# Final MLP stage: when the deferred low-half splits are issued around the last down-projection

A Trainium2 kernel in Tile, reviewed for correctness before it was run.

## The reference

~~~python
import math
import jax, jax.numpy as jnp
from jax import lax
import numpy as np
D_MODEL = 1024
BATCH = 1
SEQ = 256
DEPTH = 1
DEC_BATCH = 1
DEC_SEQ = 256
PAST_LEN = 128
HEAD_DIM = 64
N_HEADS_A = 8
N_KV_A = 2
WIN_A = 128
DILATED_GROUPS = ((128, 1), (512, 4), (2048, 16))
HB_PER_GROUP = 4
N_HEADS_B = HB_PER_GROUP * len(DILATED_GROUPS)
N_HEADS_M = 4
HEAD_DIM_M = 128
N_MEM = 256
D_FF = 4 * D_MODEL
NUM_BUCKETS = 32
MAX_DIST = 1024
N_BIAS_HEADS = N_HEADS_A + N_HEADS_B
EPS = 1e-6
NEG = -1e30
W_A = N_HEADS_A * HEAD_DIM
W_KV_A = N_KV_A * HEAD_DIM
W_B = N_HEADS_B * HEAD_DIM
W_B_OUT = HB_PER_GROUP * HEAD_DIM
W_M = N_HEADS_M * HEAD_DIM_M
IN_SPLITS = (W_A, W_KV_A, W_KV_A, W_B, W_B, W_B, W_M, D_MODEL, D_MODEL, D_MODEL)
N_IN = sum(IN_SPLITS)
kernel_name = "hybrid_gated_local_dilated_memory_encoder"
def t5_bucket(rel):
    half = NUM_BUCKETS // 2
    ret = (rel > 0).astype(np.int32) * half
    n = np.abs(rel)
    max_exact = half // 2
    large = max_exact + (np.log(np.maximum(n, 1) / max_exact) / np.log(MAX_DIST / max_exact)
                         * (half - max_exact)).astype(np.int32)
    large = np.minimum(large, half - 1)
    return (ret + np.where(n < max_exact, n, large)).astype(np.int32)
def rms_norm(x, g):
    xf = x.astype(jnp.float32)
    y = xf * lax.rsqrt(jnp.mean(xf * xf, axis=-1, keepdims=True) + EPS)
    return (y * g.astype(jnp.float32)).astype(x.dtype)
def banded_attention(q, k, v, bias_off, half, sink):
    B_, L, H, Dh = q.shape
    G = k.shape[2]
    R = H // G
    W = half
    nb = -(-L // W)
    Lp = nb * W
    pad = Lp - L
    qb = jnp.pad(q, ((0, 0), (0, pad), (0, 0), (0, 0))).reshape(B_, nb, W, G, R, Dh)
    def key_blocks(t):
        tp = jnp.pad(t, ((0, 0), (W, pad + W), (0, 0), (0, 0))).reshape(B_, nb + 2, W, G, Dh)
        return jnp.concatenate([tp[:, :-2], tp[:, 1:-1], tp[:, 2:]], axis=2)
    kb = key_blocks(k)
    vb = key_blocks(v)
    valid = np.pad(np.ones(L, bool), (W, pad + W)).reshape(nb + 2, W)
    valid = np.concatenate([valid[:-2], valid[1:-1], valid[2:]], axis=1)
    off = np.arange(3 * W)[None, :] - W - np.arange(W)[:, None]
    mask = (np.abs(off) <= W)[None] & valid[:, None, :]
    bias = bias_off[:, np.clip(off + W, 0, 2 * W)].astype(jnp.float32).reshape(G, R, W, 3 * W)
    s = jnp.einsum('bnqgrd,bnkgd->bngrqk', qb, kb,
                   preferred_element_type=jnp.float32) * (Dh ** -0.5) + bias
    s = jnp.where(mask[None, :, None, None], s, NEG)
    m = jnp.max(s, axis=-1)
    if sink is not None:
        sk = sink.astype(jnp.float32).reshape(G, R)[None, None, :, :, None]
        m = jnp.maximum(m, sk)
    p = jnp.exp(s - m[..., None])
    den = jnp.sum(p, axis=-1)
    if sink is not None:
        den = den + jnp.exp(sk - m)
    out = jnp.einsum('bngrqk,bnkgd->bnqgrd', p, vb.astype(jnp.float32))
    out = out / jnp.moveaxis(den, -1, 2)[..., None]
    out = out.reshape(B_, Lp, H, Dh)[:, :L].astype(q.dtype)
    lse = jnp.moveaxis(m + jnp.log(den), -1, 2).reshape(B_, Lp, H)[:, :L]
    return out, lse
def dilated_attention(q, k, v, rel_bias):
    B_, S, _, Dh = q.shape
    outs, lses = [], []
    for g, (win, dil) in enumerate(DILATED_GROUPS):
        hs = slice(g * HB_PER_GROUP, (g + 1) * HB_PER_GROUP)
        half = win // (2 * dil)
        Ld = S // dil
        def strided(t):
            return (t[:, :, hs].reshape(B_, Ld, dil, HB_PER_GROUP, Dh)
                    .transpose(0, 2, 1, 3, 4).reshape(B_ * dil, Ld, HB_PER_GROUP, Dh))
        cols = N_HEADS_A + g * HB_PER_GROUP
        rel = dil * np.arange(-half, half + 1)
        bias_off = rel_bias[t5_bucket(rel)][:, cols:cols + HB_PER_GROUP].T
        o, l = banded_attention(strided(q), strided(k), strided(v), bias_off, half, None)
        o = o.reshape(B_, dil, Ld, HB_PER_GROUP, Dh).transpose(0, 2, 1, 3, 4).reshape(B_, S, HB_PER_GROUP, Dh)
        l = l.reshape(B_, dil, Ld, HB_PER_GROUP).transpose(0, 2, 1, 3).reshape(B_, S, HB_PER_GROUP)
        outs.append(o)
        lses.append(l)
    w = jax.nn.softmax(jnp.stack(lses), axis=0)
    out = jnp.sum(w[..., None] * jnp.stack(outs).astype(jnp.float32), axis=0)
    return out.astype(q.dtype)
def memory_attention(q, mk, mv):
    s = jnp.einsum('bshd,bmhd->bhsm', q, mk, preferred_element_type=jnp.float32) * (q.shape[-1] ** -0.5)
    p = jax.nn.softmax(s, axis=-1)
    return jnp.einsum('bhsm,bmhd->bshd', p, mv.astype(jnp.float32)).astype(q.dtype)
def encoder_layer(x, mem, rel_bias, norm1_g, w_in, mem_norm_g, w_mem_kv, sink_logit,
                  w_branch_a, w_branch_b, w_branch_m, w_out, norm2_g, w_up, w_down):
    B_, S, _ = x.shape
    h = rms_norm(x, norm1_g)
    proj = h @ w_in
    qa, ka, va, qb, kb, vb, qm, ga, gb, gm = jnp.split(
        proj, [int(c) for c in np.cumsum(IN_SPLITS)[:-1]], axis=-1)
    bias_a = rel_bias[t5_bucket(np.arange(-WIN_A, WIN_A + 1))][:, :N_HEADS_A].T
    oa, _ = banded_attention(qa.reshape(B_, S, N_HEADS_A, HEAD_DIM),
                             ka.reshape(B_, S, N_KV_A, HEAD_DIM),
                             va.reshape(B_, S, N_KV_A, HEAD_DIM), bias_a, WIN_A, sink_logit)
    ob = dilated_attention(qb.reshape(B_, S, N_HEADS_B, HEAD_DIM),
                           kb.reshape(B_, S, N_HEADS_B, HEAD_DIM),
                           vb.reshape(B_, S, N_HEADS_B, HEAD_DIM), rel_bias)
    mkv = rms_norm(mem, mem_norm_g) @ w_mem_kv
    mk, mv = jnp.split(mkv, 2, axis=-1)
    Mn = mem.shape[1]
    om = memory_attention(qm.reshape(B_, S, N_HEADS_M, HEAD_DIM_M),
                          mk.reshape(B_, Mn, N_HEADS_M, HEAD_DIM_M),
                          mv.reshape(B_, Mn, N_HEADS_M, HEAD_DIM_M))
    merged = (jax.nn.sigmoid(ga) * (oa.reshape(B_, S, W_A) @ w_branch_a)
              + jax.nn.sigmoid(gb) * (ob.reshape(B_, S, W_B_OUT) @ w_branch_b)
              + jax.nn.sigmoid(gm) * (om.reshape(B_, S, W_M) @ w_branch_m))
    x = x + merged @ w_out
    h2 = rms_norm(x, norm2_g)
    x = x + jnp.square(jax.nn.relu(h2 @ w_up)) @ w_down
    return x
def trunk(x, mem, rel_bias, norm1_g, w_in, mem_norm_g, w_mem_kv, sink_logit,
          w_branch_a, w_branch_b, w_branch_m, w_out, norm2_g, w_up, w_down, final_norm_g):
    for layer in range(DEPTH):
        x = encoder_layer(x, mem, rel_bias, norm1_g[layer], w_in[layer], mem_norm_g[layer],
                          w_mem_kv[layer], sink_logit[layer], w_branch_a[layer], w_branch_b[layer],
                          w_branch_m[layer], w_out[layer], norm2_g[layer], w_up[layer], w_down[layer])
    return rms_norm(x, final_norm_g)
def setup_inputs(seed: int = 0) -> dict:
    key = jax.random.key(seed)
    ks = jax.random.split(key, 20)
    f32 = jnp.float32
    def dense(k, shape):
        return jax.random.normal(k, shape, f32) * (shape[-2] ** -0.5)
    def gain(k, shape):
        return 1.0 + 0.1 * jax.random.normal(k, shape, f32)
    return {
        "x_prompt": jax.random.normal(ks[0], (BATCH, SEQ, D_MODEL), f32),
        "x_sample": jax.random.normal(ks[1], (DEC_BATCH, DEC_SEQ, D_MODEL), f32),
        "mem_prompt": jax.random.normal(ks[2], (BATCH, N_MEM, D_MODEL), f32),
        "mem_sample": jax.random.normal(ks[3], (DEC_BATCH, N_MEM, D_MODEL), f32),
        "rel_bias": 0.5 * jax.random.normal(ks[4], (NUM_BUCKETS, N_BIAS_HEADS), f32),
        "norm1_g": gain(ks[5], (DEPTH, D_MODEL)),
        "w_in": dense(ks[6], (DEPTH, D_MODEL, N_IN)),
        "mem_norm_g": gain(ks[7], (DEPTH, D_MODEL)),
        "w_mem_kv": dense(ks[8], (DEPTH, D_MODEL, 2 * W_M)),
        "sink_logit": 0.5 * jax.random.normal(ks[9], (DEPTH, N_HEADS_A), f32),
        "w_branch_a": dense(ks[10], (DEPTH, W_A, D_MODEL)),
        "w_branch_b": dense(ks[11], (DEPTH, W_B_OUT, D_MODEL)),
        "w_branch_m": dense(ks[12], (DEPTH, W_M, D_MODEL)),
        "w_out": dense(ks[13], (DEPTH, D_MODEL, D_MODEL)),
        "norm2_g": gain(ks[14], (DEPTH, D_MODEL)),
        "w_up": dense(ks[15], (DEPTH, D_MODEL, D_FF)),
        "w_down": dense(ks[16], (DEPTH, D_FF, D_MODEL)),
        "final_norm_g": gain(ks[17], (D_MODEL,)),
    }
def reference(x_prompt, x_sample, mem_prompt, mem_sample, rel_bias, norm1_g, w_in, mem_norm_g,
              w_mem_kv, sink_logit, w_branch_a, w_branch_b, w_branch_m, w_out, norm2_g, w_up,
              w_down, final_norm_g):
    y_prompt = trunk(x_prompt, mem_prompt, rel_bias, norm1_g, w_in, mem_norm_g, w_mem_kv, sink_logit,
                     w_branch_a, w_branch_b, w_branch_m, w_out, norm2_g, w_up, w_down, final_norm_g)
    y_sample = trunk(x_sample, mem_sample, rel_bias, norm1_g, w_in, mem_norm_g, w_mem_kv, sink_logit,
                     w_branch_a, w_branch_b, w_branch_m, w_out, norm2_g, w_up, w_down, final_norm_g)
    return (y_prompt, y_sample)
_drawn_inputs = setup_inputs
def setup_inputs(seed=0):
    import zlib
    import numpy as np
    out = dict(_drawn_inputs(seed))
    spreads = {}
    factors = {'mem_norm_g': 6.249, 'sink_logit': 42.251, 'rel_bias': 3.676}
    for name, (base, spread) in spreads.items():
        noise = np.random.default_rng([zlib.crc32(name.encode()), seed]).standard_normal(out[name].shape)
        drawn = base * np.exp(spread * noise) if base else spread * noise
        out[name] = __import__('jax').numpy.asarray(drawn.astype(out[name].dtype))
    for name, factor in factors.items():
        out[name] = (out[name] * factor).astype(out[name].dtype)
    return out
~~~

## The kernel before

This version read memory that it had not written, or went out of bounds:

~~~text
RuntimeError: Attempt to read data for sbuf tensor f1247_6822 (id: 958) accessed memory that's potentially conflicting with
  - f1203_6605 (line 74, id: 922)
~~~

~~~python
import math
from contextlib import ExitStack
import numpy as np
import concourse.bass as bass
import concourse.tile as tile
from concourse import mybir
from concourse._compat import with_exitstack
F32 = mybir.dt.float32
F32R = mybir.dt.float32r
AF = mybir.ActivationFunctionType
ALU = mybir.AluOpType
AX = mybir.AxisListType
P = 128
D = 1024
KD = D // P
T = 512
NT = T // P
S = 256
EPS = 1e-6
NEG = -1e30
DIL = 4
NH_A, NH_B = 8, 4
NPH = 2 * DIL - 1
PH = 128
HD, HD_M = 64, 128
def _t5_bucket(rel):
    half = 16
    ret = (rel > 0).astype(np.int32) * half
    n = np.abs(rel)
    max_exact = half // 2
    large = max_exact + (np.log(np.maximum(n, 1) / max_exact) / np.log(1024 / max_exact)
                         * (half - max_exact)).astype(np.int32)
    large = np.minimum(large, half - 1)
    return (ret + np.where(n < max_exact, n, large)).astype(np.int32)
def _constants():
    n = np.arange(PH) - 63
    off = DIL * n[None, :] + np.arange(NPH)[:, None] - (DIL - 1)
    oh = np.zeros((36, NPH, PH), np.float32)
    b = _t5_bucket(off)
    for i in range(32):
        oh[i] = b == i
    oh[32] = np.abs(off) > 128
    oh[33] = np.abs(off) > 64
    oh[34] = 0.0
    oh[35] = off % 16 != 0
    neg = np.zeros((4, 20), np.float32)
    for kind, (h0, n) in enumerate(((0, 8), (8, 4), (12, 4), (16, 4))):
        neg[kind, h0:h0 + n] = NEG
    return oh, neg
class InOrder:
    def __init__(self, tc, engine):
        self.tc, self.engine = tc, engine
    def __getattr__(self, name):
        method = getattr(self.engine, name)
        def call(*args, **kw):
            return self.tc.keep_in_program_order(method(*args, **kw))
        return call
@with_exitstack
def encoder_kernel(ctx: ExitStack, tc: tile.TileContext, a: dict, out: bass.AP):
    nc = tc.nc
    V, A, E = (InOrder(tc, e) for e in (nc.vector, nc.scalar, nc.tensor))
    G, SP = nc.gpsimd, nc.sync
    sb = ctx.enter_context(tc.tile_pool(name="sb", bufs=1))
    ps = ctx.enter_context(tc.tile_pool(name="ps", bufs=8, space=bass.MemoryType.PSUM))
    dr = ctx.enter_context(tc.tile_pool(name="dr", bufs=1, space=bass.MemoryType.DRAM))
    stages = ExitStack()
    at = [stages.enter_context(tc.tile_pool(name="at", bufs=1))]
    ctx.callback(stages.close)
    cnt = [0]
    def nm(s):
        cnt[0] += 1
        return f"{s}{cnt[0]}"
    def s4(s="s"):
        return sb.tile([P, 2, T], F32R, tag="s4", name=nm(s), bufs=21)
    def h2(s="h", dt=F32):
        return sb.tile([P, T], dt, tag="h2", name=nm(s), bufs=20)
    def bank(s="ps"):
        return ps.tile([P, 512], F32, tag="ps", name=nm(s))
    def const(s, shape, dt=F32):
        return sb.tile(shape, dt, name=s, tag=s, bufs=1)
    def small(s, n, bufs=6):
        return sb.tile([P, n], F32, tag=s, name=nm(s), bufs=bufs)
    def f(x):
        return x.bitcast(F32)
    def wide(s):
        return at[0].tile([P, 512], F32, tag="bias", name=nm(s), bufs=3, padded_shape=[P, 768])
    PHS = ((0, 4), (4, NPH))
    oh = [wide("oh") for _ in PHS]
    ones = const("ones", [P, P])
    V.memset(ones, 1.0)
    gains = const("gains", [P, 3, KD])
    SP.dma_start(gains, a["gains"])
    ident = const("ident", [P, P])
    tab = const("tab", [36, 20])
    sink = const("sink", [P, NH_A])
    mhalf = const("mhalf", [P, NT])
    V.memset(mhalf, -0.5)
    def load_consts():
        SP.dma_start(ident, a["ident"])
        SP.dma_start(tab[0:32], a["rel_bias"])
        SP.dma_start(tab[32:36], a["neg"])
        SP.dma_start(sink, bass.AP(tensor=a["sink"].tensor, offset=a["sink"].offset, ap=[[0, P], [1, NH_A]]))
        for (f0, f1), o in zip(PHS, oh):
            SP.dma_start(o[0:36, :(f1 - f0) * PH], a["onehot"][:, f0 * PH:f1 * PH])
    p = bank("warm")
    for i in range(12):
        E.matmul(p[:, :P], ones, ones, start=True, stop=True)
    units = []
    def unit(fn, *srcs):
        units.append((fn, srcs))
    def raw_tile():
        return sb.tile([P, 1024], F32, tag="raw", name=nm("raw"), bufs=2)
    def w_tile():
        return sb.tile([P, 1024], F32R, tag="w", name=nm("w"), bufs=10)
    sub = [V]
    def halves(raw, hi, lo, c):
        A.activation(hi[:, c], raw[:, c], AF.Copy)
        sub[0].tensor_tensor(lo[:, c], raw[:, c], f(hi[:, c]), op=ALU.subtract)
    def chunk(src, n=1024):
        raw, hi, lo = raw_tile(), w_tile(), w_tile()
        SP.dma_start(raw[:, :n], src)
        halves(raw, hi, lo, slice(0, n))
        return hi, lo
    ahead = [1]
    lows = []
    def lower(keep=0):
        for fn in lows[:len(lows) - keep]:
            fn()
        del lows[:len(lows) - keep]
    def run():
        need = [(i, s) for i, (_, srcs) in enumerate(units) for s in srcs]
        got, at = [[] for _ in units], 0
        done = 0
        for i, (fn, srcs) in enumerate(units):
            done += len(srcs)
            for fetch in (True, False):
                while at < min(len(need), done + (0 if fetch else ahead[0])):
                    u, s = need[at]
                    got[u].append(s[0]() if callable(s[0]) else chunk(*s))
                    at += 1
                if fetch:
                    lower()
                    fn(*got[i])
    def mm3(o, wh, wl, xh, xl, first, last, more=False):
        E.matmul(o, wh, xh, start=first, stop=False, skip_group_check=more)
        E.matmul(o, wh, xl, start=False, stop=False, skip_group_check=more)
        E.matmul(o, wl, xh, start=False, stop=last, skip_group_check=more)
    def fm(w, X, o):
        n = len(X)
        for k in range(n):
            c = slice(k * P, (k + 1) * P)
            mm3(o, w[0][:, c], w[1][:, c], X[k][:, 0], X[k][:, 1], k == 0, k == n - 1)
    def tm(X, srcs, n, after):
        kk = KD // len(srcs)
        banks = []
        def step(w, i, ts=range(NT)):
            if i == 0:
                banks.extend(bank() for _ in range(NT))
            for t in ts:
                for j in range(kk):
                    k = i * kk + j
                    c = slice(t * P, (t + 1) * P)
                    wc = slice(j * n, (j + 1) * n)
                    mm3(banks[t][:, :n], X[k][:, 0, c], X[k][:, 1, c], w[0][:, wc], w[1][:, wc],
                        k == 0, k == KD - 1)
                if i == len(srcs) - 1:
                    after(t, banks[t][:, :n])
        return [(lambda w, ts=range(NT), i=i: step(w, i, ts), (src, kk * n)) for i, src in enumerate(srcs)]
    def two(src, hi, lo, scale=None):
        A.activation(hi, src, AF.Copy, scale=1.0 if scale is None else scale)
        if scale is None:
            V.tensor_tensor(lo, src, f(hi), op=ALU.subtract)
        else:
            V.scalar_tensor_tensor(lo, src, scale, f(hi), op0=ALU.mult, op1=ALU.subtract)
    def square(accs, r, k, keep=False):
        q = h2("sq") if keep else r
        A.activation(q, r, AF.Square)
        if k < 2:
            accs.append(q)
        else:
            (G, V)[k % 2].tensor_tensor(accs[k % 2], accs[k % 2], q, op=ALU.add)
    def rstd_of(accs, name):
        p = bank()
        for t in range(NT):
            for i in range(2):
                E.matmul(p[:, t:t + 1], accs[i][:, t * P:(t + 1) * P], ones[:, 0:1], start=(i == 0), stop=(i == 1))
        ms = const(name + "ms", [P, NT])
        V.tensor_scalar(ms, p[:, :NT], 1.0 / D, EPS, op0=ALU.mult, op1=ALU.add)
        rp = const(name + "rp", [P, NT])
        G.tensor_tensor(rp, ms, mhalf, op=ALU.pow)
        dg = h2(name + "d")
        V.tensor_tensor(dg.rearrange("p (t c) -> p t c", c=P),
                        ident.unsqueeze(1).to_broadcast([P, NT, P]),
                        rp.unsqueeze(2).to_broadcast([P, NT, P]), op=ALU.mult)
        return rp, dg
    def rows_of(dg):
        p = bank()
        E.matmul(p, ones, dg, start=True, stop=True)
        rf = h2("rf")
        A.activation(rf, p, AF.Copy)
        return rf
    XM, RM, RX, X = [], [], [], []
    MK, MV, mr, pk, xs = [], [], [], [], []
    later = []
    def mem_load(*ks):
        for k in ks:
            r = h2("mr")
            SP.dma_start(r, a["memT"][:, k])
            RM.append(r)
    def mem_split(*ks):
        for k in ks:
            x = s4("m")
            A.activation(x[:, 0], RM[k], AF.Copy, scale=gains[:, 1, k:k + 1])
            V.scalar_tensor_tensor(x[:, 1], RM[k], gains[:, 1, k:k + 1], f(x[:, 0]), op0=ALU.mult,
                                   op1=ALU.subtract)
            XM.append(x)
    def mem_k(w, i, j):
        k = 2 * i + j
        if k == 0:
            pk.extend(bank() for _ in range(4))
        x = XM[k]
        if k == 0:
            for n, (i, xi) in enumerate(((0, 0), (1, 0), (0, 1))):
                for h in range(4):
                    E.matmul(pk[h], w[i][:, h * P:(h + 1) * P], x[:, xi], start=(n == 0), stop=False)
            return
        for h in range(4):
            c = slice(j * 512 + h * P, j * 512 + (h + 1) * P)
            mm3(pk[h], w[0][:, c], w[1][:, c], x[:, 0], x[:, 1], k == 0, k == KD - 1)
    def x_load(*ks):
        for k in ks:
            r = h2("xr")
            SP.dma_start(r, a["xT"][:, k])
            RX.append(r)
    def mem_start():
        msq = []
        ws = [(raw_tile() if i < 2 else sb.tile([P, 1024], F32, tag="s4", name=nm("raw"), bufs=21),
               w_tile(), w_tile()) for i in range(3)]
        two = (slice(0, 512), slice(512, 1024))
        both = slice(0, 1024)
        def w_load(i, cs=(both,)):
            for c in cs:
                (SP if i else A).dma_start(ws[i][0][:, c], a["w_mem"][i][:, c])
        w_load(0, two)
        mem_load(0, 1, 2, 3)
        w_load(1)
        mem_load(4, 5)
        w_load(2)
        mem_load(6, 7)
        load_consts()
        x_load(0, 1, 2, 3)
        for k in range(2):
            halves(*ws[0], two[k])
            mem_split(k)
            mem_k(ws[0][1:], 0, k)
        mem_split(2, 3)
        halves(*ws[1], both)
        ws.append((raw_tile(), w_tile(), w_tile()))
        w_load(3)
        x_load(4, 5, 6, 7)
        mem_k(ws[1][1:], 1, 0)
        mem_k(ws[1][1:], 1, 1)
        mem_split(4, 5)
        halves(*ws[2], both)
        for k in range(4):
            square(msq, RM[k], k)
        mem_k(ws[2][1:], 2, 0)
        mem_k(ws[2][1:], 2, 1)
        mem_split(6, 7)
        for k in range(4, KD):
            square(msq, RM[k], k)
        halves(*ws[3], both)
        mem_k(ws[3][1:], 3, 0)
        rp, dg = rstd_of(msq, "m")
        return ws[3], rp, dg
    def mem_last(w, rp, dg):
        mem_k(w[1:], 3, 1)
        mr.extend((rp, rows_of(dg)))
    st = []
    unit(lambda: st.extend(mem_start()))
    unit(lambda: mem_last(*st))
    def mem_keys():
        for h in range(4):
            m = h2("mk")
            V.tensor_tensor(m, pk[h], mr[1], op=ALU.mult)
            MK.append(m)
    def mem_keys_split():
        for h in range(4):
            x = s4("mk")
            two(MK[h], x[:, 0], x[:, 1])
            MK[h] = x
    unit(mem_keys)
    def mem_v(t, p):
        m = s4("mv")
        two(p, m[:, 0], m[:, 1], mr[0][:, t:t + 1])
        MV.append(m)
    vu = tm(XM, [a["w_mem"][4 + i] for i in range(4)], 512, lambda t, p: later.append(lambda: mem_v(t, p)))
    def x_rows():
        xs.append(rows_of(xs[2][1]))
    def x_split(*ks):
        for k in ks:
            if k < KD:
                r = RX[k]
                V.scalar_tensor_tensor(r, r, gains[:, 0, k:k + 1], xs[3], op0=ALU.mult, op1=ALU.mult)
            if k:
                r, x = RX[k - 1], s4("x")
                A.activation(x[:, 0], r, AF.Copy)
                V.tensor_tensor(x[:, 1], r, f(x[:, 0]), op=ALU.subtract)
                X.append(x)
    def x_squares():
        for k in range(KD):
            square(xs, RX[k], k, True)
    unit(x_squares)
    unit(*vu[0])
    scr = dr.tile([20, NPH, PH], F32, name="scr")
    def tables():
        for (f0, f1), o in zip(PHS, oh):
            w = (f1 - f0) * PH
            p = bank()
            E.matmul(p[0:20, :w], tab, o[0:36, :w], start=True, stop=True)
            ts = wide("tb")
            V.tensor_copy(ts[0:20, :w], p[0:20, :w])
            tbs.append(ts)
    tbs = []
    def spread():
        for (f0, f1), ts in zip(PHS, tbs):
            for ph in range(f0, f1):
                n = 20 if ph == NPH // 2 else 12
                c = slice((ph - f0) * PH, (ph - f0 + 1) * PH)
                G.dma_start(scr[0:n, ph], ts[0:n, c])
    unit(tables)
    unit(lambda: xs.append(rstd_of(xs, "x")))
    held = []
    unit(lambda w: (held.append(w), vu[1][0](w, (0, 1))), vu[1][1])
    unit(spread)
    unit(x_rows)
    unit(lambda: x_split(0, 1))
    unit(lambda: vu[1][0](held[0], (2, 3)))
    unit(lambda: x_split(2, 3, 4))
    unit(lambda: ahead.__setitem__(0, 2))
    unit(*vu[2])
    unit(lambda: x_split(5, 6, 7, 8))
    unit(*vu[3])
    def bias_rows(dst, h, hstep, nh, ph, nph):
        src = bass.AP(tensor=scr.tensor, offset=scr.offset + (h * NPH + ph) * PH,
                      ap=[[1, 64], [hstep * NPH * PH, nh], [PH, nph], [1, 64]])
        SP.dma_start(dst.rearrange("p h (r j) -> p h r j", j=64), src)
    def sm_tile():
        return at[0].tile([P, 2, 384], F32, tag="sp", name=nm("sp"), bufs=3)
    def bias_tile():
        return at[0].tile([P, 2, 384], F32, tag="bias", name=nm("bias"), bufs=3)
    biases = []
    def fetch_bias(h, dilated):
        bt = bias_tile()
        for rq in range(4):
            i, rl = divmod(rq, 2)
            ro = slice(rl * 64, (rl + 1) * 64)
            bias_rows(bt[ro, i:i + 1, :S], 8 * dilated + h, 1, 1, 3 - rq, 4)
            if dilated:
                bias_rows(bt[ro, i:i + 1, S:].rearrange("p i (g k) -> p (i g) k", g=2), 12 + h, 4, 2, 3, 1)
        biases.append(bt)
    def exps(s, src, w, st, scale=1.0):
        for i in range(2):
            A.activation(s[:, i, :w], src(i), AF.Exp, bias=st[:, i:i + 1], scale=scale,
                         accum_out=st[:, 2 + i:3 + i])
    def norm(s, w, st):
        V.reciprocal(st[:, 6:8], st[:, 2:4])
        G.tensor_tensor(s[:, :, :w], s[:, :, :w], st[:, 6:8].unsqueeze(2).to_broadcast([P, 2, w]), op=ALU.mult)
    def turn(s, k0, n):
        b = bank("tp")
        for k in range(n):
            for i in range(2):
                E.transpose(b[:, (2 * k + i) * P:(2 * k + i + 1) * P], s[:, i, (k0 + k) * P:(k0 + k + 1) * P],
                            ident)
        return b
    OM, OA, OB = [None] * 4, [None] * 4, [None] * 2
    q_m, q_a, k_a, VA, VB, V12, QB = {}, {}, {}, [], [], {}, {}
    HALF = (slice(0, 64), slice(64, 128))
    def att_m(h, b):
        r = {}
        def s0():
            q = q_m[h]
            p = bank("sc").rearrange("p (i k) -> p i k", i=2)
            for i in range(2):
                c, k = slice(b * S + i * P, b * S + (i + 1) * P), slice(b * S, (b + 1) * S)
                mm3(p[:, i], q[:, 0, c], q[:, 1, c], MK[h][:, 0, k], MK[h][:, 1, k], True, True)
            s, st = sm_tile(), small("st", 8)
            sc = HD_M ** -0.5
            V.tensor_reduce(st[:, 4:6], p, axis=AX.X, op=ALU.max)
            V.tensor_scalar(st[:, 0:2], st[:, 4:6], -sc, None, op0=ALU.mult)
            exps(s, lambda i: p[:, i], S, st, sc)
            r["s"], r["norm"] = s, lambda: norm(s, S, st)
        def s1():
            r["t"] = turn_two(r["s"])
        def s2():
            o = bank("o")
            for k in range(2):
                v, c, t = MV[2 * b + k], slice(h * P, (h + 1) * P), r["t"][:, :, k * S:(k + 1) * S]
                mm3(o[:, :S], v[:, 0, c], v[:, 1, c], t[:, 0], t[:, 1], k == 0, k == 1)
            if b == 0:
                OM[h] = s4("om")
            c = slice(b * S, (b + 1) * S)
            two(o[:, :S], OM[h][:, 0, c], OM[h][:, 1, c])
        return s0, lambda: r["norm"](), s1, s2
    def by64(x):
        return x.rearrange("p (r j) -> p r j", j=64)
    def turned(x):
        x = by64(x)
        return bass.AP(tensor=x.tensor, offset=x.offset + 63, ap=[*x.ap[:-1], [-1, 64]])
    def split_q(p, scale):
        QQ = s4("qq")
        for e in range(2):
            A.activation(by64(QQ[HALF[e], e]), turned(p[HALF[e]]), AF.Copy, scale=scale)
        for e in range(2):
            u, l = HALF[e], HALF[1 - e]
            V.scalar_tensor_tensor(by64(QQ[l, e]), turned(p[u]), scale, by64(f(QQ[u, e])), op0=ALU.mult,
                                   op1=ALU.subtract)
        return QQ
    def split_k(p):
        KK, KL = s4("kk"), s4("kl")
        for e in range(2):
            for d in range(2):
                A.activation(KK[HALF[d], e], p[HALF[e]], AF.Copy)
        for e in range(2):
            for d in range(2):
                V.tensor_tensor(KL[HALF[d], e], p[HALF[e]], f(KK[HALF[d], e]), op=ALU.subtract)
        return KK, KL
    def scores(o, QQ, KKL, e, b, i):
        c = slice(b * S + i * P, b * S + (i + 1) * P)
        k = slice(b * S, (b + 1) * S)
        for n, K in enumerate(KKL):
            E.matmul(o, QQ[:, e, c], K[:, e, k], start=(n == 0), stop=(n == 1))
    def turn_two(s):
        t = at[0].tile([P, 2, 512], F32R, tag="pT", name=nm("pT"), bufs=2)
        two(turn(s, 0, 2), t[:, 0], t[:, 1])
        return t
    def values(o, v, t, k, last):
        for n in range(2):
            E.matmul(o, v[k], t[:, n, k * S:(k + 1) * S], start=(k == n == 0), stop=last and n == 1)
    def head_out(o, r, O, e, b):
        if b == 0:
            r["sum"] = h2("sum")
        x = h2("lo")
        A.activation(x[HALF[0], :S], o[HALF[1], :S], AF.Copy)
        V.tensor_tensor(turned(r["sum"][HALF[e], b * S:(b + 1) * S]), by64(o[HALF[0], :S]), by64(x[HALF[0], :S]),
                        op=ALU.add)
        if b:
            h = r["sum"][HALF[e]]
            G.tensor_copy(O[HALF[e], 0], h)
            G.tensor_tensor(O[HALF[e], 1], h, f(O[HALF[e], 0]), op=ALU.subtract)
    def att_a(j, e):
        both = {}
        h = j + 4 * e
        def one(b):
            r = {}
            def s0():
                if b == 0:
                    both["bias"] = biases.pop(0)
                p = bank("sc").rearrange("p (i k) -> p i k", i=2)
                s, st = sm_tile(), small("st", 8)
                for i in range(2):
                    scores(p[:, i], q_a[j], k_a[0], e, b, i)
                for i in range(2):
                    V.tensor_tensor_reduce(s[:, i, :S], p[:, i], both["bias"][:, i, :S], scale=1.0,
                                           scalar=sink[:, h:h + 1], op0=ALU.add, op1=ALU.max,
                                           accum_out=st[:, 4 + i:5 + i])
                V.tensor_scalar(st[:, 0:2], st[:, 4:6], -1.0, None, op0=ALU.mult)
                exps(s, lambda i: s[:, i, :S], S, st)
                A.activation(st[:, 4:6], st[:, 0:2], AF.Exp, bias=sink[:, h:h + 1])
                V.tensor_tensor(st[:, 2:4], st[:, 2:4], st[:, 4:6], op=ALU.add)
                r["s"], r["norm"] = s, lambda: norm(s, S, st)
            def s1():
                r["t"] = turn_two(r["s"])
            def s2():
                o = bank("o")
                for k in range(2):
                    values(o[:, :S], [VA[2 * b + i][:, e] for i in range(2)], r["t"], k, k == 1)
                if OA[j] is None:
                    OA[j] = s4("oa")
                head_out(o, both, OA[j], e, b)
            return s0, lambda: r["norm"](), s1, s2
        return [one(b) for b in range(2)]
    def att_b(j, e):
        both = {}
        h = 2 * j + e
        pr = HALF[e]
        def one(b):
            r = {}
            def s0():
                if b == 0:
                    both["bias"] = biases.pop(0)
                s, st = sm_tile(), small("st", 8)
                for i in range(2):
                    p = bank("sc")
                    scores(p[:, :S], QB[j, 0, 0], QB[j, 0, 1], e, b, i)
                    for rl in range(2):
                        c = slice(b * S + i * P + rl * 64, b * S + i * P + rl * 64 + 64)
                        for g in range(2):
                            E.matmul(p[HALF[rl], S + g * 64:S + (g + 1) * 64],
                                     QB[j, 1 + g, 0][pr, c], QB[j, 1 + g, 1][pr, c], start=True, stop=True)
                    V.tensor_tensor_reduce(s[:, i], p[:, :384], both["bias"][:, i], scale=1.0, scalar=NEG,
                                           op0=ALU.add, op1=ALU.max, accum_out=st[:, 4 + i:5 + i])
                V.tensor_scalar(st[:, 0:2], st[:, 4:6], -1.0, None, op0=ALU.mult)
                exps(s, lambda i: s[:, i], 384, st)
                r["s"], r["norm"] = s, lambda: norm(s, 384, st)
            def s1():
                r["t"] = turn_two(r["s"])
                r["t2"] = h2("pT")
                V.tensor_copy(r["t2"][:, :S], turn(r["s"], 2, 1)[:, :S])
            def s2():
                o = bank("o")
                v = [VB[2 * b + k][:, h] for k in range(2)]
                values(o[:, :S], v, r["t"], 0, False)
                for rk in range(4):
                    c = slice(rk * 64, (rk + 1) * 64)
                    E.matmul(o[HALF[0], c], V12[b, rk][:, h * 64:(h + 1) * 64], r["t2"][:, c], start=False,
                             stop=False)
                values(o[:, :S], v, r["t"], 1, True)
                if OB[j] is None:
                    OB[j] = s4("ob")
                head_out(o, both, OB[j], e, b)
            return s0, lambda: r["norm"](), s1, s2
        return [one(b) for b in range(2)]
    def flush(n=2):
        for fn in later[:n]:
            fn()
        del later[:n]
    def proj(src, use):
        def go(w):
            p = bank()
            fm(w, X, p)
            later.append(lambda: use(p))
        return go, (src,)
    QS = HD ** -0.5
    def put(d, k, scale=1.0, query=False):
        def use(p):
            d[k] = h2("q")
            A.activation(by64(d[k]), turned(p) if query else by64(p), AF.Copy, scale=scale)
        return use
    def put_split(d, k, how, *args):
        return lambda p: d.__setitem__(k, how(p, *args))
    def split_m(p):
        x = s4("qm")
        two(p, x[:, 0], x[:, 1])
        return x
    P_m = [proj(a["w_qm"][h], put_split(q_m, h, split_m)) for h in range(4)]
    P_a = [proj(a["w_a"][j], put_split(q_a, j, split_q, QS)) for j in range(4)]
    P_ka = proj(a["w_a"][4], put_split(k_a, 0, split_k))
    P_b = []
    for j in range(2):
        P_b += [proj(a["w_b"][6 * j], put_split(QB, (j, 0, 0), split_q, QS)),
                proj(a["w_b"][6 * j + 1], put_split(QB, (j, 0, 1), split_k))]
        P_b += [proj(a["w_b"][6 * j + 2 * g + n], put(QB, (j, g, n), 1.0 if n else QS, not n))
                for g in (1, 2) for n in range(2)]
    GM = {}
    P_gm = [proj(a["w_g"][ff, 2], put(GM, ff)) for ff in range(KD)]
    def put_v1(t, p):
        if t % 2 == 0:
            va = h2("va", F32R)
            VA.extend(va.rearrange("p (t e n) -> p t e n", t=2, e=2)[:, i] for i in range(2))
        vb = h2("vb", F32R).rearrange("p (h n) -> p h n", h=4)
        VB.append(vb)
        for v, src, n in ((VA[t], p[:, :P], 2), (vb, p[:, P:384], 4)):
            two(src.rearrange("p (h n) -> p h n", h=n), v[:, :, :64], v[:, :, 64:])
    def put_v12(t, p):
        b, i = divmod(t, 2)
        for rl in range(2):
            v = at[0].tile([P, S], F32, tag="v12", name=nm("v12"), bufs=8)
            A.activation(v[HALF[0]], p[HALF[rl], :S], AF.Copy)
            V.tensor_copy(v[HALF[1]], p[HALF[rl], S:])
            V12[b, 2 * i + rl] = v
    def delayed(put):
        return lambda t, p: later.append(lambda: put(t, p))
    P_v1 = tm(X, [a["w_v1"][i] for i in range(4)], 384, delayed(put_v1))
    P_v2 = tm(X, [a["w_v2"][i] for i in range(4)], 512, delayed(put_v12))
    att = ([att_m(h, b) for h in range(4) for b in range(2)]
           + [u for j in range(4) for e in range(2) for u in att_a(j, e)]
           + [u for j in range(2) for e in range(2) for u in att_b(j, e)])
    fill = (P_m[1:2] + [P_ka] + P_m[2:3] + P_a[0:1] + P_m[3:4] + P_v1
            + P_a[1:2] + P_v2 + P_a[2:3] + P_b[0:3] + P_a[3:4] + P_b[3:9]
            + P_b[9:12] + P_gm)
    wanted = [(j + 4 * e, 0) for j in range(4) for e in range(2)] + [(h, 1) for h in range(4)]
    unit(lambda: flush(9))
    unit(mem_keys_split)
    unit(lambda: ahead.__setitem__(0, 3))
    unit(lambda: sub.__setitem__(0, G))
    unit(*P_m[0])
    unit(flush)
    unit(*fill.pop(0))
    for n in range(len(att) + 3):
        if n % 2 == 0 and n >= 4 and wanted:
            unit(lambda hd=wanted.pop(0): fetch_bias(*hd))
        for stage, lag in ((3, 3), (1, 1), (2, 2), (0, 0)):
            if 0 <= n - lag < len(att):
                unit(att[n - lag][stage])
        unit(flush)
        if fill:
            unit(*fill.pop(0))
    unit(lambda: flush(9))
    unit(lambda: sub.__setitem__(0, V))
    while fill:
        unit(*fill.pop(0))
        unit(flush)
    MG, wb, sg = [], [], {}
    def gate(w, ff, br):
        p = bank()
        fm(w, X, p)
        g = h2("g")
        A.activation(g, p, AF.Sigmoid)
        sg[ff, br] = g
    def branches(w, *more):
        ff = len(MG)
        if more:
            wb[:] = more
        A.activation(GM[ff], GM[ff], AF.Sigmoid)
        sg[ff, 2] = GM[ff]
        c0 = (ff % 4) * 256
        parts = ((w[0][:, :512], w[1][:, :512], OA), (wb[0][0][:, c0:c0 + 256], wb[0][1][:, c0:c0 + 256], OB),
                 (w[0][:, 512:], w[1][:, 512:], OM))
        for br, (wh, wl, O) in enumerate(parts):
            p = bank()
            fm((wh, wl), O, p)
            V.tensor_tensor(sg[ff, br], p, sg[ff, br], op=ALU.mult)
        eng = V if ff == KD - 1 else G
        eng.tensor_tensor(sg[ff, 0], sg[ff, 0], sg[ff, 1], op=ALU.add)
        eng.tensor_tensor(sg[ff, 0], sg[ff, 0], sg[ff, 2], op=ALU.add)
        MG.append(sg[ff, 0])
    M = []
    def merge(*ks):
        for k in ks:
            x = s4("mg")
            A.activation(x[:, 0], MG[k], AF.Copy)
            (V, G)[k % 2 if k < KD - 1 else 0].tensor_tensor(x[:, 1], MG[k], f(x[:, 0]), op=ALU.subtract)
            M.append(x)
    for ff in range(KD):
        for br in range(2):
            unit(lambda w, ff=ff, br=br: gate(w, ff, br), (a["w_g"][ff, br],))
        if ff == KD - 1:
            unit(lambda: merge(*range(KD - 1)))
        unit(branches, (a["w_bam"][ff],), *([(a["w_bb"][ff // 4],)] if ff % 4 == 0 else []))
    unit(lambda: merge(KD - 1))
    X1, H = [], []
    def out_proj(w):
        ff = len(H)
        r = h2("xr")
        A.dma_start(r, a["xT"][:, ff])
        p = bank()
        fm(w, M, p)
        V.tensor_tensor(r, p, r, op=ALU.add)
        X1.append(r)
        x = s4("h")
        A.activation(x[:, 0], r, AF.Copy, scale=gains[:, 2, ff:ff + 1])
        V.scalar_tensor_tensor(x[:, 1], r, gains[:, 2, ff:ff + 1], f(x[:, 0]), op0=ALU.mult,
                               op1=ALU.subtract)
        H.append(x)
    for ff in range(KD):
        unit(out_proj, (a["w_o"][ff],))
    NC = 8
    ss = const("ss", [P, NT, 2])
    rr = const("rr", [P, NT])
    fs = const("fs", [P, NT, 3])
    fr = const("fr", [P, NT])
    x1d = dr.tile([NT, P, D], F32, name="x1d")
    def mlp_pool():
        stages.close()
        at[0] = stages.enter_context(tc.tile_pool(name="ml", bufs=1))
    def block_tile():
        return at[0].tile([P, 1024], F32, tag="blk", name=nm("blk"), bufs=8)
    def turn_x1(t, hh):
        b = bank("tp")
        for i in range(4):
            E.transpose(b[:, i * P:(i + 1) * P], X1[4 * hh + i][:, t * P:(t + 1) * P], ident)
        x = h2("xt")
        A.activation(x, b, AF.Copy)
        A.activation(h2("junk"), b, AF.Square, accum_out=ss[:, t, hh:hh + 1])
        A.dma_start(x1d[t, :, hh * 512:(hh + 1) * 512], x)
    def inv_ms():
        V.tensor_tensor(rr, ss[:, :, 0], ss[:, :, 1], op=ALU.add)
        V.tensor_scalar(rr, rr, 1.0 / D, EPS, op0=ALU.mult, op1=ALU.add)
        V.reciprocal(rr, rr)
    UP, blocks = {}, {}
    up_bank = {}
    def up(w, ff, half):
        if half == 0:
            up_bank[ff] = w, bank()
        w, p = up_bank[ff]
        for k in range(4 * half, 4 * half + 4):
            c = slice(k * P, (k + 1) * P)
            mm3(p, w[0][:, c], w[1][:, c], H[k][:, 0], H[k][:, 1], k == 0, k == KD - 1)
        flush(9)
        if half:
            later.append(lambda: put_up(ff, p))
    def put_up(ff, p):
        c, m = divmod(ff, 4)
        if m % 2 == 0:
            UP[c, m // 2] = sb.tile([P, 2, T], F32, tag="s4", name=nm("u"), bufs=21)
        r, u = h2("r"), UP[c, m // 2][:, m % 2]
        A.activation(r, p, AF.Relu)
        A.activation(u, r, AF.Square)
        if c == NC - 1:
            x = s4("f")
            A.activation(x[:, 0], u, AF.Copy)
            lows.append(lambda: V.tensor_tensor(x[:, 1], u, f(x[:, 0]), op=ALU.subtract))
            LAST.append(x)
    LAST = []
    def block(c, n):
        k, h = ((0, 0), (0, 1), (1, 0), (1, 1))[("11", "12", "21", "22").index(n)]
        return a["w_dn"][c // 2, h, 2 * (c % 2) + k]
    def load_blocks(c):
        if c in blocks:
            return
        t = {n: block_tile() for n in "T2BC"}
        for n, b in (("T", "11"), ("2", "21"), ("C", "12"), ("B", "22")):
            SP.dma_start(t[n], block(c, b))
        G.dma_start(t["C"], block(c, "22"), accum_op=ALU.add)
        blocks[c] = t
    def parts(c, n):
        def go():
            load_blocks(c)
            hi, lo = w_tile(), w_tile()
            src = blocks[c][n[0]]
            A.activation(hi, src, AF.Copy)
            def low():
                V.tensor_tensor(lo, src, f(hi), op=ALU.subtract)
                if n[1:]:
                    G.dma_start(src, block(c, n[1:]), accum_op=ALU.add)
            lows.append(low)
            return hi, lo
        return go
    forms = {}
    def form(c, name):
        lo, hi = UP[c, 0], UP[c, 1]
        A11, A21, A12, A22 = lo[:, :, :S], lo[:, :, S:], hi[:, :, :S], hi[:, :, S:]
        def less(u, v):
            d = h2("f").rearrange("p (j t) -> p j t", j=2)
            V.tensor_tensor(d, u, v, op=ALU.subtract)
            return d
        if name in ("P1", "P2", "Q4"):
            src = {"P1": A11, "P2": A12, "Q4": A22}[name]
        elif name == "Q5":
            src = forms[c, "S1"] = less(A21, A22)
        elif name == "Q6":
            src = forms[c, "S2"] = less(A11, forms.pop((c, "S1")))
        elif name == "P7":
            src = less(A11, A21)
        else:
            src = less(A12, forms.pop((c, "S2")))
        x = s4("f")
        xh, xl = (x[:, i].rearrange("p (j t) -> p j t", j=2) for i in range(2))
        A.activation(xh, src, AF.Copy)
        lows.append(lambda: V.tensor_tensor(xl, src, f(xh), op=ALU.subtract))
        forms[c, name] = x
    acc, banks = {}, {}
    def add_to(k, i, p, op=ALU.add):
        if (k, i) in acc:
            V.tensor_tensor(acc[k, i], acc[k, i], p, op=op)
        else:
            acc[k, i] = h2("acc")
            A.activation(acc[k, i], p, AF.Copy, scale=1.0 if op == ALU.add else -1.0)
    PRODUCTS = dict(P1=("T12", "a", "V", -1), P2=("2", "a", "11", 1), Q5=("T22", "d", "G", 1),
                    Q6=("T21", "c", "V", 1), P7=("C", "e", "G", -1), Q3=("B", "d", "12", 1), Q4=("T", "e", "21", 1))
    def product(w, c, name):
        _, bk, to, sign = PRODUCTS[name]
        x = forms.pop((c, name))
        new = name in ("P1", "Q5", "Q6", "P7")
        for i in range(2):
            if new:
                banks[bk, i] = bank()
            p = banks[bk, i]
            for j in range(2):
                t = slice(j * S + i * P, j * S + (i + 1) * P)
                k = slice(j * 512, (j + 1) * 512)
                mm3(p, x[:, 0, t], x[:, 1, t], w[0][:, k], w[1][:, k], new and j == 0, j == 1, not new)
        flush(9)
        ps_ = [banks[bk, i] for i in range(2)]
        later.append(lambda: [add_to(to, i, ps_[i], ALU.add if sign > 0 else ALU.subtract) for i in range(2)])
    xt, gf = {}, []
    def fetch_x1():
        for t in range(NT):
            xt[t] = sb.tile([P, 2, 512], F32, tag="s4", name=nm("xt"), bufs=21)
            SP.dma_start(xt[t], x1d[t].rearrange("p (h n) -> p h n", h=2))
        g = sb.tile([P, 2, 512], F32, tag="s4", name=nm("gf"), bufs=21)
        SP.dma_start(g, bass.AP(tensor=a["gf"].tensor, offset=a["gf"].offset, ap=[[0, P], [T, 2], [1, T]]))
        gf.append(g)
    def scaled(y, t, src):
        V.scalar_tensor_tensor(y, src, rr[:, t:t + 1], y, op0=ALU.mult, op1=ALU.add)
    def combine(t):
        i = t % 2
        for hh, k in enumerate(("11", "12") if t < 2 else ("21", "G")):
            if k != "11":
                V.tensor_tensor(acc[k, i], acc[k, i], acc["V", i], op=ALU.subtract if k == "21" else ALU.add)
            scaled(xt[t][:, hh], t, acc[k, i])
    def last_down(t, *ws):
        c = slice(t * P, (t + 1) * P)
        flush(9)
        later.append(lambda: combine(t))
        for hh in range(2):
            cols = ((0, 256), (256, 512)) if t == NT - 1 and hh else ((0, 512),)
            for part, (n0, n1) in enumerate(cols):
                p = bank()[:, :n1 - n0]
                for k in range(4):
                    x, w = LAST[k], ws[2 * (k // 2) + hh]
                    n = slice((k % 2) * 512 + n0, (k % 2) * 512 + n1)
                    mm3(p, x[:, 0, c], x[:, 1, c], w[0][:, n], w[1][:, n], k == 0, k == 3)
                later.append(lambda hh=hh, p=p, n0=n0, n1=n1, part=part: finish(t, hh, p, n0, n1, hh + part))
        later.append(lambda: final(t, 2 + (t == NT - 1)))
        if t == NT - 1:
            flush(9)
    def finish(t, hh, p, n0, n1, at_):
        y = xt[t][:, hh, n0:n1]
        scaled(y, t, p)
        A.activation(h2("junk")[:, n0:n1], y, AF.Square, accum_out=fs[:, t, at_:at_ + 1])
        V.tensor_tensor(y, y, gf[0][:, hh, n0:n1], op=ALU.mult)
    def final(t, n):
        r = fr[:, t:t + 1]
        V.tensor_reduce(r, fs[:, t, :n], axis=AX.X, op=ALU.add)
        V.tensor_scalar(r, r, 1.0 / D, EPS, op0=ALU.mult, op1=ALU.add)
        G.tensor_tensor(r, r, mhalf[:, 0:1], op=ALU.pow)
        A.activation(xt[t][:, 0], xt[t][:, 0], AF.Copy, scale=r)
        V.tensor_scalar(xt[t][:, 1], xt[t][:, 1], r, None, op0=ALU.mult)
        for hh in range(2):
            (A, SP)[hh].dma_start(out[t * P:(t + 1) * P, hh * 512:(hh + 1) * 512], xt[t][:, hh])
    unit(mlp_pool)
    ORDER = ("P1", "P2", "Q5", "Q6", "P7", "Q3", "Q4")
    def make(c, n):
        unit(lambda: form(c, ORDER[n]))
    for c in range(NC):
        for h in range(8):
            ff, half = 4 * c + h // 2, h % 2
            unit(lambda *w, ff=ff, half=half: up(w[0] if w else None, ff, half), *([(a["w_up"][ff],)] if half == 0 else []))
            if c == 0:
                unit(lambda h=h: turn_x1(h % 4, h // 4))
            if h == 1 and c < NC - 1:
                unit(lambda c=c: load_blocks(c))
            if c and h < 7:
                for n in ((1, 2) if h == 0 else (h + 2,)):
                    if n < 7:
                        make(c - 1, n)
                unit(lambda w, c=c - 1, n=ORDER[h]: product(w, c, n), (parts(c - 1, PRODUCTS[ORDER[h]][0]),))
        if c == 0:
            unit(inv_ms)
            unit(lambda: ahead.__setitem__(0, 3))
        if c < NC - 1:
            make(c, 0)
    unit(fetch_x1)
    held = []
    unit(lambda *w: (held.extend(w), last_down(0, *w)), *[(block(NC - 1, n),) for n in ("11", "12", "21", "22")])
    for t in range(1, NT):
        unit(lambda t=t: last_down(t, *held))
    run()
def _tokens(x):
    return x.reshape(S // DIL, DIL, D).transpose(1, 0, 2).reshape(S, D)
def _cols(w, n):
    return w.reshape(KD, P, n, P).transpose(2, 1, 0, 3).reshape(n, P, KD * P)
def _rows(w):
    return w.reshape(4, 2, P, -1).transpose(0, 2, 1, 3).reshape(4, P, -1)
def _layout(i):
    w = i["w_in"][0]
    at = np.cumsum([0, 512, 128, 128, 768, 768, 768, 512, 1024, 1024, 1024])
    qa, ka, va, qb, kb, vb, qm, ga, gb, gm = (w[:, at[n]:at[n + 1]] for n in range(10))
    o = {}
    x = np.concatenate([_tokens(i["x_prompt"]), _tokens(i["x_sample"])])
    o["xT"] = x.T.reshape(KD, P, T).transpose(1, 0, 2)
    m = np.concatenate([i["mem_prompt"][0], i["mem_sample"][0]])
    o["memT"] = m.T.reshape(KD, P, T).transpose(1, 0, 2)
    o["gains"] = np.stack([i["norm1_g"][0], i["mem_norm_g"][0], i["norm2_g"][0]]).reshape(3, KD, P).transpose(2, 0, 1)
    o["gf"] = i["final_norm_g"].reshape(1, D)
    o["sink"] = i["sink_logit"].reshape(1, NH_A)
    o["rel_bias"] = i["rel_bias"]
    o["ident"] = np.eye(P, dtype=np.float32)
    oh, neg = _constants()
    o["onehot"] = oh.reshape(36, NPH * PH)
    o["neg"] = neg
    wm = i["w_mem_kv"][0]
    o["w_mem"] = np.concatenate([_rows(wm[:, :512]), _rows(wm[:, 512:])])
    o["w_qm"] = _cols(qm, 4)
    qap = qa.reshape(D, 2, 4, 64).transpose(0, 2, 1, 3).reshape(D, 512)
    o["w_a"] = _cols(np.concatenate([qap, ka], 1), 5)
    o["w_v1"] = _rows(np.concatenate([va, vb[:, :256]], 1))
    o["w_v2"] = _rows(vb[:, 256:])
    tiles = []
    for j in range(2):
        for g in range(3):
            c = slice(g * 256 + j * P, g * 256 + (j + 1) * P)
            tiles += [qb[:, c], kb[:, c]]
    o["w_b"] = _cols(np.concatenate(tiles, 1), 12)
    o["w_g"] = np.stack([_cols(g, 8) for g in (ga, gb, gm)], 1)
    wa = i["w_branch_a"][0].reshape(2, 4, 64, D).transpose(1, 0, 2, 3).reshape(4, P, 8, P)
    wm = i["w_branch_m"][0].reshape(4, P, 8, P)
    o["w_bam"] = np.concatenate([wa, wm]).transpose(2, 1, 0, 3).reshape(8, P, 8 * P)
    o["w_bb"] = i["w_branch_b"][0].reshape(2, P, 2, 4, P).transpose(2, 1, 3, 0, 4).reshape(2, P, 8 * P)
    o["w_o"] = _cols(i["w_out"][0], 8)
    o["w_up"] = _cols(i["w_up"][0], 32)
    o["w_dn"] = i["w_down"][0].reshape(4, 4, 2, P, 2, 512).transpose(0, 4, 1, 3, 2, 5).reshape(4, 2, 4, P, 1024)
    return {k: np.ascontiguousarray(v) for k, v in o.items()}
def kernel(**inputs):
    import concourse.bacc as bacc
    from concourse.bass_utils import run_bass_kernel_spmd
    nc = bacc.Bacc("TRN2", target_bir_lowering=False, num_devices=1)
    arrays, args = {}, {}
    for name, v in _layout({k: np.asarray(v) for k, v in inputs.items()}).items():
        arrays["in_" + name] = v
        args[name] = nc.dram_tensor("in_" + name, v.shape, mybir.dt.from_np(v.dtype), kind="ExternalInput").ap()
    out = nc.dram_tensor("out", (T, D), F32, kind="ExternalOutput").ap()
    with tile.TileContext(nc) as tc:
        encoder_kernel(tc, args, out)
    r = run_bass_kernel_spmd(nc, [arrays], core_ids=[0])
    y = np.asarray(r.results[0]["out"]).reshape(2, DIL, S // DIL, D).transpose(0, 2, 1, 3).reshape(2, 1, S, D)
    return np.ascontiguousarray(y[0]), np.ascontiguousarray(y[1])
~~~

## The change

fp32 operands are split into a rounded high half and a low remainder, and some of the low-half subtractions (in `put_up`, `parts` and `form`) are queued in `lows` so that they stay off the critical path. In the last down-projection the final up-projection tile is evacuated by a flush inside the stage itself, so its low half is queued after the regular drain has run. The change drains the queue once more at that point, so every tile in `LAST` is complete before the matmuls read it. The arithmetic and the tile budget are unchanged.

~~~diff
--- before.py
+++ after.py
@@ -792,8 +792,9 @@
             scaled(xt[t][:, hh], t, acc[k, i])
     def last_down(t, *ws):
         c = slice(t * P, (t + 1) * P)
         flush(9)
+        lower()
         later.append(lambda: combine(t))
         for hh in range(2):
             cols = ((0, 256), (256, 512)) if t == NT - 1 and hh else ((0, 512),)
             for part, (n0, n1) in enumerate(cols):
~~~

## The check

The check is the build for the chip, then a run in the instruction-level simulator with its race detector on. The run must end, and the outputs must be finite and agree with the reference within bounds. The ways it can end:

A. it passes
B. a data race: two accesses to the same memory (SBUF, PSUM or DRAM) that nothing orders, a PSUM bank conflict among them
C. a semaphore race: a wait that different increments can meet, or an increment or clear that is not ordered with a wait and can change what the wait sees
D. deadlock or hang: instructions wait on each other for ever, whether the build finds the cycle, the simulator stops, or the run times out
E. NaN or inf turns up in an output or on the way
F. wrong values: finite, but they differ from the reference by more than the check allows
G. a read of memory that was never written or still holds another tile's data, or an access out of bounds
H. the build refuses the kernel: no space, an operand or instruction that the hardware rules do not allow, or a check of the builder such as low-precision accumulation
I. the chip stops the program with an error

## The review, before the run

**The reported fault.** `up(31, 1)` leaves `put_up(31)` in `later`. No product follows at h = 7 and `fetch_x1` does not flush, so `flush(9)` inside `last_down(0)` runs it. That creates `LAST[3]`, writes `x[:, 0]` and queues the write of `x[:, 1]`. `run()` had called `lower()` before `fn`, so the old matmuls read `x[:, 1]` first.

Counting `nm` names backwards with `LAST[3]` as f1247 puts the P7 form tile of chunk 6 at f1203, which matches the message. The new `lower()` sits after the flush and before the first `mm3`. For t = 1..3 it finds an empty list. This fault is closed.

**Other deferred lows.** `form` runs as its own unit, and the next unit's `lower()` precedes the product. `parts` adds to T only inside its low. With `ahead` at 3, each one-source unit triggers one fetch, and a `lower()` stands between fetches. So T22 is read after the T12 accumulation. Safe.

**Slots.** `s4` near the end holds 8 H, 2 UP, 4 LAST, 4 xt and 1 gf, which is 19 of 21. The change allocates nothing. V's new subtraction waits only on A's earlier writes, and E waits on V, so there is no cycle.

**PSUM.** P1/P2, Q5/Q3 and P7/Q4 share banks. The add that reads the first product is flushed by an intervening `up` before the second accumulates. The seven products expand to the right four output blocks with the signs in `PRODUCTS` and `combine`.

**Tail indexing.** `LAST[k]` pairs with `ws[2 * (k // 2) + hh]` and columns `(k % 2) * 512`. That matches `w_dn` if `ws` is (11, 12, 21, 22). `fs` columns 0, 1 and 2 match `n` in `final`.

**What `ws` really is.** This place deserves the least trust. For t = 0 the arguments come straight from the unit. For t = 1..3 the call is `last_down(t, *held)`.

`held = []` is assigned twice in the body of `encoder_kernel`, so there is one variable. No unit executes until `run()`, after the second assignment. The early lambda `(held.append(w), vu[1][0](w, (0, 1)))` therefore appends to the second list, and `vu[1][0](held[0], (2, 3))` still works from it. Later `held.extend(w)` gives five entries: [memory-value weights, B11, B12, B21, B22].

For t = 1..3 every index is off by one:
- hh = 0, k = 0, 1 uses the `w_mem[5]` pair instead of B11.
- hh = 1, k = 0, 1 uses B11 instead of B12.
- hh = 0, k = 2, 3 uses B12 instead of B21.
- hh = 1, k = 2, 3 uses B21 instead of B22.

**How that shows.** All five pairs are [P, 1024] F32R and fully written (`kk * n` = 2 × 512), so nothing is out of bounds or unwritten. The late reads keep the memory pair's two `w` slots until the end. `wb` likewise outlives many later `w` tiles, so slots are freed after the last access.

The peak is five pairs, for instance the four blocks plus this one, or `wb`, three prefetched and this one. That is exactly 10 slots, so no deadlock appears, and the earlier version did build with the same lifetimes. No stale-slot read or race follows either.

**Size of the error.** The last chunk is 512 of 4096 hidden rows. Its proper contribution has a standard deviation of about sqrt(512 × 1.5 / 4096) ≈ 0.43 before the residual. Replacing it with unrelated weights, of variance 1/1024 in the `w_mem` case, shifts rows 128..511 by several tenths and up to about 0.9. Values stay finite. Half of the prompt rows and all sample rows are wrong, far outside rounding.

**NaN.** The row maximum is subtracted inside the exponentials, and the variances carry EPS. Nothing there is doubtful.

Chances: A 2%, B 2%, C 1%, D 2%, E 1%, F 88%, G 3%, H 1%, I 0%.

Forecast: F.

## The result

The version gave wrong values.

~~~text
output 0 (1, 256, 1024): relative error 1.734e-01 (under 2e-2 is asked for); farthest at (0, 210, 347): 0.1787855178117752 for 1.7035218477249146
output 1 (1, 256, 1024): relative error 2.500e-01 (under 2e-2 is asked for); farthest at (0, 19, 124): 0.33278632164001465 for -1.6527302265167236
~~~

## The repair

A later version passed the same check. Against the failing version:

~~~diff
--- before.py
+++ after.py
@@ -844,10 +844,10 @@
         if c < NC - 1:
             make(c, 0)
     unit(fetch_x1)
-    held = []
-    unit(lambda *w: (held.extend(w), last_down(0, *w)), *[(block(NC - 1, n),) for n in ("11", "12", "21", "22")])
+    kept = []
+    unit(lambda *w: (kept.extend(w), last_down(0, *w)), *[(block(NC - 1, n),) for n in ("11", "12", "21", "22")])
     for t in range(1, NT):
-        unit(lambda t=t: last_down(t, *held))
+        unit(lambda t=t: last_down(t, *kept))
     run()
 def _tokens(x):
     return x.reshape(S // DIL, DIL, D).transpose(1, 0, 2).reshape(S, D)
~~~

## Why

**The cause.** `held = []` stands twice in the body of `encoder_kernel`: once before the memory-value units and once before the last down-projection. Both are the same local variable. A Python lambda reads such a variable when it is called, and `unit` only appends to `units`. Nothing is called until `run()` on the last line, when `held` already names the second list.

**Order of events inside `run()`.**
1. `(held.append(w), vu[1][0](w, (0, 1)))` puts the hi/lo pair of `w_mem[5]` into the second list.
2. `vu[1][0](held[0], (2, 3))` reads it back correctly, so the memory values are right.
3. `held.extend(w)` appends B11, B12, B21 and B22, which makes five entries. `last_down(0, *w)` takes the four directly from the unit, so t = 0 is right.
4. `last_down(t, *held)` for t = 1, 2, 3 passes all five.

In those three trips `ws[2 * (k // 2) + hh]` is one entry off. For hh = 0 the products use the `w_mem[5]` pair where B11 belongs, and B12 where B21 belongs. For hh = 1 they use B11 for B12, and B21 for B22.

**Match with the message.** Tiles t = 1..3 are kernel rows 128..511. `kernel` maps row r·64 + j of each half to token 4j + r. Token 210 of output 0 is r = 2, j = 52, which is row 180 in t = 1. Token 19 of output 1 is r = 3, j = 4, which is row 256 + 196 = 452 in t = 3. Both columns, 347 and 124, lie in hh = 0, the half whose products use the `w_mem[5]` pair.

Output 0 has half its rows affected and output 1 has all of them. If the relative error is a ratio of norms, the first should be about 1/√2 of the second. The printed figures give 0.1734 / 0.2500 = 0.69.

**Why nothing stopped earlier.** All five pairs are fully written tiles of one shape and dtype. Tile keeps each alive until its last reader, so every matmul is legal and ordered.

**The change under review.** The added `lower()` did not cause this. The `held` lines are identical in the version before, which stopped first on a read of an unwritten low half. Removing that stop let the run reach the comparison.

**The repair.** The second list is renamed `kept` at its assignment, in `kept.extend(w)` and in `*kept`. These three lines work together. `kept` holds only the four blocks, so `ws` has the same order for every t. The early lambdas keep `held` to themselves. This cures the fault, because the matmuls now receive the right operands, and that version passed with no other change. It also ends the life of the `w_mem[5]` pair at its last use among the memory values. `lower()` stays in the passing version; it is not what made the values in t = 1..3 wrong.

**Not settled.** The message does not define its relative error and prints only the farthest point. That rows 0..127 were right in the failing run is read from the code.

## On a chip

The fault would do the same harm on a chip: the program built from this code names the wrong weight tiles in its matmuls, so rows 128..511 would come out finite and wrong with nothing to raise an error. This rests on the kernel's code; no run on a chip is shown.

## The review in hindsight

The review was right in both letter and cause. The deciding step was to ask what `ws` holds for t = 1..3 rather than only for t = 0: "there is one variable. No unit executes until `run()`, after the second assignment." From there it listed the five entries and the shifted index for each hh and k, and the three-line rename removes exactly that shift. Its forecast that half the prompt rows and all sample rows are wrong fits the two printed errors.

It also closed the reported read fault by code order and did not take that closure as a reason to pass.

One real flaw is the size estimate. "Several tenths and up to about 0.9" is a spread taken before the residual and the final norm, yet it reads like a bound on the shift. The farthest points differ by about 1.52 and 1.99 after the norm. The estimate was far above the 2e-2 limit either way, so the forecast did not depend on it.

## What to carry to other kernels

In a kernel that queues lambdas and calls them later, look for every name that is assigned twice in the enclosing function: a lambda that does not bind the name as a default argument sees the assignment in force when it is called, even if it was queued before that assignment. Where a list is unpacked into positional arguments, count its entries at call time on every trip; here trip 0 got its operands by another route and was right. When a change clears an early error, read on through the code behind it, since the earlier stop may have hidden a second fault. A wrong but fully written tile of the same shape can pass every memory and ordering check, and then the comparison with the reference is the check that shows it.
